# A change to a kernel

A Trainium2 kernel in raw Bass. Each change is traced through the code before it is run; then its result is given, and at the end why.

## The inputs

From the reference program:

~~~python
D_MODEL = 1024
BATCH = 1
SEQ = 512
DEPTH = 1
CHUNK = 64
N_META = 16
N_HEADS = 8
HEAD_DIM = 64
V_HEAD_DIM = 2 * HEAD_DIM
ATT_QK = N_HEADS * 2 * HEAD_DIM
ATT_V = N_HEADS * V_HEAD_DIM
CONV_CH = D_MODEL
CONV_K = 31
D_FF = 2816
FFN_CONV_K = 3
QB = 128
NEG_INF = -1e30
IN_COLS = 2 * ATT_QK + ATT_V + 2 * CONV_CH + 2 * D_MODEL
DEPTH_2 = 2
EXPAND = 2
D_MIX = EXPAND * D_MODEL
D_CONV = D_MIX // 2
D_RET = D_MIX - D_CONV
CONV_GROUPS = 8
CONV_K_2 = 3
RET_HEADS = 8
RET_HEAD_DIM = D_RET // RET_HEADS
CHUNK_2 = 128
ROPE_BASE = 10000.0
NORM_EPS = 1e-6
IN_COLS_2 = 4 * D_CONV + 4 * D_RET
_drawn_inputs = setup_inputs
def setup_inputs(seed=0):
    out = dict(first_inputs(seed))
    for name, value in second_inputs(seed + 1).items():
        if name != "x":
            out[name + "_2"] = value
    return out
def setup_inputs(seed=0):
    import zlib
    import numpy as np
    out = dict(_drawn_inputs(seed))
    spreads = {}
    factors = {'conv_ln_b': 3.718}
    for name, (base, spread) in spreads.items():
        noise = np.random.default_rng([zlib.crc32(name.encode()), seed]).standard_normal(out[name].shape)
        drawn = base * np.exp(spread * noise) if base else spread * noise
        out[name] = __import__('jax').numpy.asarray(drawn.astype(out[name].dtype))
    for name, factor in factors.items():
        out[name] = (out[name] * factor).astype(out[name].dtype)
    return out
~~~

## The kernel

This version passes the check below. Parts that the changes do not touch are left out, as marked.

~~~python
import concourse.bass as bass
from concourse import mybir
from contextlib import ExitStack
P = 128
D = 1024
KT = D // P
SEQ = 512
META = 16
T1 = META + SEQ
ROW = 576
LOW = 256
HIGH = T1 - LOW
CW = 256
NQT = SEQ // P
HD = 64
CHUNK = 64
TAPS = 31
PAD = TAPS - 1
DFF = 2816
FT = DFF // P
FTAPS = 3
FPAD = FTAPS - 1
LAYERS = 2
RH = 8
LAMBDA_INIT = 0.2
NEG = -1e30
TWO_PI = 6.283185307179586
# ... lines 28 to 30 left out
ROUND = 12582912.0
PI_MAX = 3.1415925
B_GLU, B_ATT, B_CO, B_WO, B_FF, B_LAY = 0, 4, 14, 16, 18, 35
LAY_B = 20
LAY_F = 36
LAY_E = 28
FF_B = 6
C_DW, C_FW = 0, 256
C_FB = C_FW + 132
C_SUB = C_FB + 44
C_V = 512
V_CB, V_LW, V_LB, V_MIX, V_FFN, V_PRE, V_ADD = [C_V + 8 * n for n in range(6)] + [C_V + 56]
C_C2 = C_V + 80
ST_MIX, ST_HEADS, ST_LN, ST_FFN, ST_LAY = 0, 1, 5, 6, 7
LAY_ST = 6
LAY_BC = 2
ST_END = ST_LAY + LAYERS * LAY_ST
BC_MIX, BC_LN, BC_FFN, BC_LAY = range(4)
BC_END = BC_LAY + LAYERS * LAY_BC
KINDS = [None, 0, 1, 2, 3]
UNITS = 10
SM_STEPS = 2 * (2 + 3 * 3 + 7)
G_TAPS = 10
A_TAPS = TAPS - G_TAPS
def build(nc, io, out):
    fp32, f32r, i32 = mybir.dt.float32, mybir.dt.float32r, mybir.dt.int32
    ALU, ACT, AX = mybir.AluOpType, mybir.ActivationFunctionType, mybir.AxisListType
    ds = bass.ds
    def rows(w):
        return w.rearrange("(m p) n -> p m n", p=P)
# ... lines 61 to 66 left out
    with ctx:
        def sb(name, shape, dt=fp32, at=None):
            return (at or ctx).enter_context(nc.sbuf_tensor(name, shape, dt))
        def sem(name):
            return ctx.enter_context(nc.semaphore(name))
# ... lines 72 to 78 left out
        ssum = sb("ssum", [P, T1])
        sq = sb("sq", [P, 2, T1])
        nf = sb("nf", [P, 2, T1])
        rb = sb("rb", [P, 2, T1])
        var = sb("var", [P, 10])
        pw = sb("pw", [P, 10])
        minus_half = sb("minus_half", [P, 10])
        neg_lam = sb("neg_lam", [P, 1])
        mx = sb("mx", [P, 2, 2])
        mx3 = sb("mx3", [P, 2, 2])
        es = sb("es", [P, 2, 4])
        eu = sb("eu", [P, UNITS, 4])
        ms = sb("ms", [P, UNITS])
        x3 = sb("x3", [P, 2, META])
        er = sb("er", [P, 2, 2])
        freq = sb("freq", [P, 2])
        pp = sb("pp", [P, 8])
        pp2 = sb("pp2", [P, 8])
        head_ms = sb("head_ms", [P, UNITS])
        lams = sb("lams", [1, 4])
        sub_w = sb("sub_w", [P, 1])
        area = ExitStack()
        with area:
            n_hi = sb("n_hi", [P, KT, ROW], f32r, area)
            n_lo = sb("n_lo", [P, KT, ROW], f32r, area)
            conv_area = ExitStack()
            with conv_area:
                u = sb("u", [P, KT, PAD + T1], fp32, conv_area)
                y = sb("y", [P, KT, T1], fp32, conv_area)
            with ExitStack() as a:
                m_hi = sb("m_hi", [P, KT, ROW], f32r, a)
                m_lo = sb("m_lo", [P, KT, ROW], f32r, a)
                with ExitStack() as c:
                    xs = sb("xs", [P, NQT, D], fp32, c)
                    xm = sb("xm", [META, D], fp32, c)
                    prow = sb("prow", [P, 5, P], fp32, c)
                    lam4 = sb("lam4", [1, 4 * HD], fp32, c)
                    lamw = sb("lamw", [1, 2 * HD], fp32, c)
                with ExitStack() as c:
                    z = sb("z", [P, 4, FPAD + T1], fp32, c)
                    zy = sb("zy", [P, 4, T1], fp32, c)
                    outs = sb("outs", [P, 2, D], fp32, c)
            with ExitStack() as c:
                sb("conv", [P, KT * (PAD + 2 * T1)], fp32, c)
                kT = sb("kT", [P, 2, T1], fp32, c)
                qT = sb("qT", [P, 2, T1], fp32, c)
                v = sb("v", [P, NQT, CW], fp32, c)
                vm = sb("vm", [P, CW], fp32, c)
                ga = sb("ga", [P, KT, T1], fp32, c)
                oT = sb("oT", [P, KT, T1], fp32, c)
                e = sb("e", [P, 2, 2, T1], fp32, c)
# ... lines 130 to 154 left out
        def unit_col(uu):
            hh, kind = uu // 5, KINDS[uu % 5]
            return 8 + hh if kind is None else 4 * hh + kind
        def meta_turned(uu):
            return tr[0:META, 1 if KINDS[uu % 5] == 3 else 0, 3 * P:4 * P]
        acc = [ctx.enter_context(nc.psum_tensor(f"acc{j}", [P, 2, 512], fp32)) for j in range(2)]
        sc = ctx.enter_context(nc.psum_tensor("sc", [P, 2, 512], fp32))
        tr = ctx.enter_context(nc.psum_tensor("tr", [P, 2, 512], fp32))
        def st_at(kb):
            return kb * SEQ - P * (kb * (kb - 1) // 2)
        def ret_at(hh):
            return tr[:, 1 - hh, :]
        def scores_at(kb):
            w = SEQ - kb * P
            return sc[:, kb, 0:w] if kb < 2 else tr[:, 0, (kb - 2) * 256:(kb - 2) * 256 + w]
# ... lines 170 to 177 left out
        s = {n: sem(n) for n in (
            "h_zero pp hv pwh rp2 cbr z_silu cz_silu o_sc obw ld_vec ld_freq xsq_full xsums ld_par "
            "ld_small const_done pads_done pt_full pt_done x_full x_done lam_p lam_s lam_e lam_d "
            "lam_full lam_done pos_f pos_full pos_done trig_s trig_done h_full sq_full ss_full st_sum "
            "st_var st_pow st_bc rb_full nf_full nh_full n_full conv mean_sum mean_all mean_bc "
            "mean_full xc_full t_full su_full uh_full ul_full s_full s_max e_full sm a_full at_psum "
            "at_full o_psum o_full head_sq head_y ya_full m_full mh_full m_done zy0_full ff ffs_full "
# ... lines 185 to 190 left out
            def load(j, b, src, first=False, kt=KT):
                if not first:
                    sp.wait_ge(ld_x[0], 16)
                    sp.wait_ge(lo_full[j], b)
                sp.dma_start(raw[j][:, 0:kt, :], src).then_inc(raw_full[j], 16)
# ... lines 196 to 224 left out
            def feed_forward(b0, c0, m0, n, kt):
                with sp.Fori(0, n) as i:
                    load(0, i + b0, w_up[:, :, ds(i * CW + c0, CW)])
                    load(1, i + b0, w_up[:, :, ds(i * CW + (c0 + DFF), CW)])
                with sp.Fori(0, 2) as i:
                    for j in range(2):
                        load(j, i + (b0 + n), w_dn[:, ds(m0, kt), ds(i * 2 * CW + j * CW, CW)], kt=kt)
# ... lines 232 to 251 left out
        def _(pool):
# ... lines 253 to 271 left out
            def power(r, cols):
                pool.wait_ge(s["st_var"], r + 1)
                pool.tensor_tensor(pw[:, 0:cols], var[:, 0:cols], minus_half[:, 0:cols],
                                   ALU.pow).then_inc(s["st_pow"], 1)
# ... lines 276 to 283 left out
            with pool.Fori(0, 4) as i:
                power(i + ST_HEADS, 10)
                pool.wait_ge(s["conv"], i * (2 * A_TAPS) + (8 * G_TAPS + 2 * A_TAPS))
                for n in range(2):
                    pool.wait_ge(s["mean_all"], i * 2 + n + 1)
# ... lines 289 to 312 left out
        def _(pe):
# ... lines 314 to 333 left out
            def steps_in_turn(kt):
                return [(jj, [k]) for k in range(5) for jj in range(2)] + [(0, range(5, kt)), (1, range(5, kt))]
            def steps_last_late(kt):
                return [(jj, ks) for ks in (range(kt - 2), range(kt - 2, kt)) for jj in range(2)]
            def chunk(j, b, f, x_hi_, x_lo_, width, kt=KT, ready=None, steps=None, e=None):
                for jj, ks in steps(kt) if steps else ((0, range(kt)), (1, range(kt))):
                    last = tile(j, jj, f, b, x_hi_, x_lo_, width, kt, ready=None if jj else ready, part=ks, e=e)
                    if ks[-1] == kt - 1:
                        last.then_inc(acc_full[jj], 1)
            def token_sums(r, srcs, last_col):
                blocks = [q * P for q in range(NQT)] + ([last_col] if last_col else [])
                for n, src in enumerate(srcs):
                    for q, c in enumerate(blocks):
                        last = pe.matmul(sc[:, 0, n * len(blocks) + q:n * len(blocks) + q + 1],
                                         src[:, c:c + P], ones[:, 0:1], start=True, stop=True)
                last.then_inc(s["st_sum"], 1)
# ... lines 350 to 362 left out
            def late_sums(n, m):
                pe.wait_ge(s["ss_full"], n)
                for q in range(NQT):
                    pe.matmul(sc[:, 0, q:q + 1], ssum[:, q * P:(q + 1) * P], ones[:, 0:1], start=q == 0, stop=False)
                pe.wait_ge(s["sq_full"], m)
                for q in range(NQT):
                    last = pe.matmul(sc[:, 0, q:q + 1], sq[:, 1, q * P:(q + 1) * P], ones[:, 0:1], start=False,
                                     stop=q == NQT - 1)
                last.then_inc(s["st_sum"], 1)
# ... lines 372 to 405 left out
            with pe.Fori(0, 4) as i:
                b1 = i * 2 + B_ATT + 1
                f1 = i * 4 + 2 * B_ATT + 2
                def v_block(q):
# ... lines 410 to 416 left out
                    for k in range(KT):
                        for p, (x, w) in enumerate(((n_lo, w_hi), (n_hi, w_hi), (n_hi, w_lo))):
                            last = pe.matmul(dst, x[:, k, c:c + m], w[0][:, k, :],
                                             start=k == 0 and p == 0, stop=k == KT - 1 and p == 2)
                    if q >= NQT - 1:
                        last.then_inc(acc_full[jj], 1)
                done = [0]
                def fill(n):
                    for x in range(done[0], done[0] + n):
                        c, jj, k = x // (2 * KT), x // KT % 2, x % KT
                        last = tile((1, 0, 1)[c], jj, f1 + 1 + c, b1 + (c + 1) // 2, n_hi, n_lo, T1, part=[k])
                        if k == KT - 1:
                            last.then_inc(acc_full[jj], 1)
                    done[0] += n
                unit0 = i * UNITS
                def scores(uu):
                    hh, kind = uu // 5, KINDS[uu % 5]
                    if uu == 0:
                        pe.wait_ge(evac[0], f1 + 1)
                        pe.wait_ge(evac[1], f1 + 1)
                        pe.wait_ge(s["ya_full"], i * 2 + 2)
                    else:
                        pe.wait_ge(s["e_full"], unit0 + uu)
                    if kind is None:
                        pe.wait_ge(s["const_done"], 4)
                    if kind is None:
                        for m in range(2):
                            part = slice(m * HD, (m + 1) * HD)
                            pe.matmul(sc[:, m, CHUNK:CHUNK + META], qT[part, hh, META + 3 * P:T1],
                                      kT[part, hh, 512:T1], start=True, stop=True)
                    for m in range(2):
                        part = slice(m * HD, (m + 1) * HD)
                        if kind is None:
                            last = pe.matmul(sc[0:META, m, 0:META], qT[part, hh, 0:META], kT[part, hh, 0:META],
                                             start=True, stop=True)
                            continue
                        qs = qT[part, hh, META + kind * P:META + (kind + 1) * P]
                        keys = min(META + (kind + 1) * P, 512)
                        last = pe.matmul(sc[:, m, 0:keys], qs, kT[part, hh, 0:keys], start=True, stop=True)
                    last.then_inc(s["s_full"], 1)
                def turn(uu):
                    kind = KINDS[uu % 5]
                    a = e[:, uu % 2, 0]
                    m = META if kind is None else P
                    if kind is None:
                        pe.wait_ge(s["const_done"], 4)
                    pe.wait_ge(s["a_full"], unit0 + uu + 1)
                    if kind == 3:
                        pe.wait_ge(s["o_full"], unit0 + uu)
                    last = pe.transpose(meta_turned(uu)[:, 0:m], a[0:m, 0:META], ident[0:m, 0:m])
                    for q in range(0 if kind is None else kind + 1):
                        last = pe.transpose(tr[:, 0, q * P:(q + 1) * P], a[:, META + q * P:META + (q + 1) * P],
                                            ident[:, :])
                    last.then_inc(s["at_psum"], 1)
                def weigh(uu):
                    hh, kind = uu // 5, KINDS[uu % 5]
                    m = META if kind is None else P
                    hc = slice(hh * P, (hh + 1) * P)
                    if uu == 0:
                        pe.wait_ge(evac[0], f1 + 2)
                        pe.wait_ge(evac[1], f1 + 2)
                    else:
                        pe.wait_ge(s["o_full"], unit0 + uu)
                    pe.wait_ge(s["at_full"], unit0 + uu + 1)
                    n = 0 if kind is None else kind + 1
                    last = pe.matmul(tr[0:m, 1, 0:P], atm[:, 0:m], vm[:, hc], start=True, stop=n == 0)
                    for q in range(n):
                        last = pe.matmul(tr[:, 1, 0:P], at[:, q * P:(q + 1) * P], v[:, q, hc],
                                         start=False, stop=q == n - 1)
                    last.then_inc(s["o_psum"], 1)
                def back():
                    pe.wait_ge(s["o_scaled"], i * 3 + 3)
                    pe.wait_ge(s["const_done"], 4)
                    for hh in range(2):
                        for q in range(NQT):
                            pe.transpose(sc[:, hh, q * P:(q + 1) * P], o_rows[:, hh, q * P:(q + 1) * P], ident[:, :])
                        last = pe.transpose(tr[:, 0, hh * META:(hh + 1) * META], o_meta[:, hh * P:(hh + 1) * P],
                                            ident[0:META, 0:META])
                    last.then_inc(s["o_turned"], 1)
                pe.wait_ge(s["vm_zero"], 4)
                v_block(0)
                scores(0)
                v_block(1)
                v_block(2)
                scores(1)
                v_block(3)
                v_block(4)
                turn(0)
                fill(2)
                weigh(0)
                for uu, (n0, n1) in enumerate(((2, 2), (2, 2), (5, 1), (1, 1), (1, 1), (2, 2), (2, 1), (4, 1)), 2):
                    scores(uu)
                    fill(n0)
                    turn(uu - 1)
                    fill(n1)
                    weigh(uu - 1)
                fill(1)
                turn(UNITS - 1)
                fill(2)
                weigh(UNITS - 1)
                fill(10)
                back()
                fill(3)
                assert done[0] == 3 * 2 * KT
            def g_conv(a, b):
                for x in range(a, b):
                    j, jj, k = x // (2 * KT), x // KT % 2, x % KT
                    last = tile(j, jj, 2 * B_CO - 2 + j, B_CO - 1, n_hi, n_lo, T1, part=[k])
                    if k == KT - 1:
                        last.then_inc(acc_full[jj], 1)
            pe.wait_ge(s["ya_full"], 2 * 4 + 2)
            pe.wait_ge(s["mean_all"], KT + 1)
            for q, c in enumerate([q * P for q in range(NQT)] + [T1 - P]):
                last = pe.matmul(sc[:, 0, q:q + 1], ssum[:, c:c + P], ones[:, 0:1], start=True, stop=True)
            last.then_inc(s["mean_sum"], 1)
            g_conv(0, 2)
            pe.wait_ge(s["mean_v"], 1)
            for q in range(NQT + 1):
                dst = tr[:, 0, q * P:(q + 1) * P] if q < NQT else tr[:, 1, 0:META]
                rhs = ident[:, :] if q < NQT else ident[:, P - META:P]
                last = pe.matmul(dst, var[:, q:q + 1].to_broadcast([P, P]), rhs, start=True, stop=True)
            last.then_inc(s["mean_bc"], 1)
            g_conv(2, 17)
            pe.wait_ge(s["ss_full"], KT)
# ... lines 541 to 556 left out
            def feed_forward(b0, f0, g0, n, kt):
                with pe.Fori(0, n) as i:
                    for j in range(2):
                        chunk(j, i + b0, i * 2 + f0 + j, n_hi, n_lo, T1, ready=("n_full", KT) if j == 0 else None,
                              steps=None if j else steps_in_turn)
                with pe.Fori(0, 2) as i:
                    for j in range(2):
                        chunk(j, i + (b0 + n), i * 2 + (f0 + 2 * n) + j, m_hi, m_lo, SEQ, kt,
                              ready=("gl_full", g0) if j == 0 else None, steps=None if j else steps_last_late)
# ... lines 566 to 572 left out
            with pe.Fori(0, LAYERS) as l:
# ... lines 574 to 595 left out
                def head_pair(i, first):
# ... lines 597 to 599 left out
                    for q in range(NQT):
# ... lines 601 to 603 left out
                        for k in range(KT):
                            for p, (x, w) in enumerate(((s_lo, w_hi), (s_hi, w_hi), (s_hi, w_lo))):
                                last = pe.matmul(acc[jj][:, 0, (q % 2) * CW:(q % 2 + 1) * CW],
                                                 x[:, k, q * P:(q + 1) * P], w[0][:, k, :],
# ... lines 608 to 613 left out
                    def z_steps(a, b):
                        for x in range(a, b):
                            last = tile(1, x // KT, f1 + 3, b1 + 1, s_hi, s_lo, SEQ, part=[x % KT], e=e1 + 2)
                            if x % KT == KT - 1:
                                last.then_inc(acc_full[x // KT], 1)
                    def scores_t(hh):
                        if hh == 0:
                            pe.wait_ge(s["qk_full"], l * 16 + i * 4 + 4)
                        else:
                            pe.wait_ge(s["st_full"], hd0 + 1)
                        for kb in range(NQT):
                            w = SEQ - kb * P
                            dst = scores_at(kb)
                            last = pe.matmul(dst, rk[:, hh, kb * P:(kb + 1) * P], rq[:, hh, kb * P:SEQ],
                                             start=True, stop=True)
                        last.then_inc(s["st_psum"], 1)
# ... lines 630 to 642 left out
                    def turn(hh):
                        pe.wait_ge(s["retm"], hd0 + hh + 1)
                        for q in range(NQT):
                            last = pe.transpose(sc[:, hh, q * P:(q + 1) * P], rq[:, hh, q * P:(q + 1) * P], ident[:, :])
                        last.then_inc(s["turned"], 1)
# ... lines 648 to 695 left out
        def one(ap):
            return ap.rearrange("p o n -> p (o n)")
        def pair(a):
            return a[:, :, :].rearrange("p a n -> p (a n)")[:, 512 - LOW:512 + HIGH]
        @block.scalar
        def _(act):
            def hi(j, b, wait):
                act.wait_ge(raw_full[j], b * 16 + 16)
                if wait is not None:
                    act.wait_ge(wait[0], wait[1])
                act.activation(w_hi[j][:, :, :], raw[j][:, :, :], ACT.Copy).then_inc(hi_full[j], 1)
            def hi_for(j, b, f):
                hi(j, b, (acc_full[1], f - 1))
            def copy_tile(jj, f, dst, func=ACT.Copy, scale=1.0, src=None):
                act.wait_ge(acc_full[jj], f + 1)
                act.activation(dst, pair(acc[jj]) if src is None else src, func, scale=scale).then_inc(evac[jj], 1)
            def square(n, t, src, wait, j=None, width=T1, first=False):
                act.wait_ge(wait[0], wait[1])
                if not first:
                    act.wait_ge(s["ss_full"], n + t - 1)
                act.activation(sq[:, t % 2 if j is None else j, 0:width], src, ACT.Square).then_inc(s["sq_full"], 1)
            def rstd(r, srcs, meta):
                act.wait_ge(s["st_bc"], r + 1)
                for n, src in enumerate(srcs):
                    last = act.activation(rb[:, n, 0:SEQ], src[:, 0, :], ACT.Copy)
                    if meta:
                        last = act.activation(rb[:, n, SEQ:T1], src[:, 1, 0:META], ACT.Copy)
                last.then_inc(s["rb_full"], 1)
            def round_n(idx, width):
                for t in range(KT):
                    act.wait_ge(s["nf_full"], idx + (t + 1))
                    act.activation(n_hi[:, t, 0:width], nf[:, t % 2, 0:width], ACT.Copy).then_inc(s["nh_full"], 1)
            for n, name in enumerate(("lambda_q1", "lambda_k1", "lambda_q2", "lambda_k2")):
                act.dma_start(lam4[:, n * HD:(n + 1) * HD], io[name]).then_inc(s["ld_small"], 16)
            for q in range(NQT + 1):
                c, n = (META + q * P, P) if q < NQT else (0, META)
# ... lines 732 to 745 left out
            def glu(i, f):
                for jj in range(2):
                    copy_tile(jj, f, sq[:, jj, :], ACT.Sigmoid)
                hi_for(0, i + B_GLU + 1, f + 2)
            glu(0, 0)
# ... lines 751 to 755 left out
            for jj in range(2):
                copy_tile(jj, 2 * B_ATT, qT[:, jj, :], scale=HD ** -0.5)
            hi_for(0, B_ATT + 1, 2 * B_ATT + 2)
            def heads(i, last):
                b1 = i * 2 + B_ATT + 1
                f1 = i * 4 + 2 * B_ATT + 2
                unit0 = i * UNITS
                for jj in range(2):
                    copy_tile(jj, f1 - 1, kT[:, jj, :])
                hi_for(1, b1, f1 + 1)
                def exps(uu):
                    kind, r = KINDS[uu % 5], uu % 2
                    m = META if kind is None else P
                    keys = META if kind is None else min(META + (kind + 1) * P, 512)
                    act.wait_ge(s["s_max"], unit0 + uu + 1)
                    if kind is None:
                        act.activation(x3[:, :, :], sc[:, :, CHUNK:CHUNK + META], ACT.Copy).then_inc(s["x3_full"], 1)
                    c = unit_col(uu)
                    for x in range(2):
                        last = act.activation(e[0:m, r, x, 0:keys], sc[0:m, x, 0:keys], ACT.Exp,
                                              bias=mx[0:m, r, x:x + 1], accum_out=eu[0:m, c, x:x + 1])
                        if kind == 3:
                            last = act.activation(e[:, r, x, 512:T1], x3[:, x, :], ACT.Exp,
                                                  bias=mx[:, r, x:x + 1], accum_out=eu[:, c, 2 + x:3 + x])
                    last.then_inc(s["e_full"], 1)
                def copy_at(uu):
                    kind = KINDS[uu % 5]
                    m = META if kind is None else P
                    act.wait_ge(s["at_psum"], unit0 + uu + 1)
                    if kind is not None:
                        n = (kind + 1) * P
                        act.activation(at[:, 0:n], tr[:, 0, 0:n], ACT.Copy)
                    act.activation(atm[0:META, 0:m], meta_turned(uu)[:, 0:m], ACT.Copy).then_inc(s["at_full"], 1)
                def copy_o(uu):
                    hh, kind = uu // 5, KINDS[uu % 5]
                    m = META if kind is None else P
                    dst = o_meta[:, hh * P:(hh + 1) * P] if kind is None else o_rows[:, hh, kind * P:(kind + 1) * P]
                    act.wait_ge(s["o_psum"], unit0 + uu + 1)
                    act.activation(dst, tr[0:m, 1, 0:P], ACT.Copy)
                    act.activation(sq[0:m, 1, 0:P], tr[0:m, 1, 0:P], ACT.Square, scale=P ** -0.5,
                                   accum_out=ms[0:m, unit_col(uu):unit_col(uu) + 1]).then_inc(s["o_full"], 1)
                act.wait_ge(s["vm_zero"], 4)
                exps(0)
                exps(1)
                copy_tile(0, f1, v[:, :, :].rearrange("p (a q) n -> p a (q n)", a=2), src=acc[0][:, :, :])
                copy_tile(1, f1, vm[0:META, :], src=acc[1][0:META, 0, 0:CW])
                copy_at(0)
                copy_o(0)
                hi_for(0, b1 + 1, f1 + 2)
                for uu in range(2, UNITS):
                    if uu % 5 == 4:
                        exps(uu)
                        copy_at(uu - 1)
                    else:
                        copy_at(uu - 1)
                        exps(uu)
                    if uu == UNITS - 1:
                        for jj in range(2):
                            if last:
                                copy_tile(jj, f1 + 2, ga[:, jj, :], ACT.Tanh, scale=0.5)
                            else:
                                copy_tile(jj, f1 + 2, qT[:, jj, :], scale=HD ** -0.5)
                    copy_o(uu - 1)
                    if uu in (3, 5):
                        jj = (uu - 3) // 2
                        copy_tile(jj, f1 + 1, one(ga[:, ds(i * 2 + jj, 1), :]), ACT.Tanh, scale=0.5)
                    if uu == 6:
                        hi_for(1, b1 + 1, f1 + 3)
                copy_at(UNITS - 1)
                copy_o(UNITS - 1)
                hi_for(0, b1 + 2, f1 + 4)
            with act.Fori(0, 3) as i:
                heads(i, False)
            heads(3, True)
            def g_conv(j, f, t):
                for jj in range(2):
                    act.wait_ge(s["ya_full"], t + jj + 3)
                    copy_tile(jj, f, ga[:, t + jj, :], ACT.Tanh, scale=0.5)
            g_conv(1, 2 * B_CO - 3, 2)
            hi_for(1, B_CO - 1, 2 * B_CO - 1)
            act.wait_ge(s["mean_bc"], 1)
            act.activation(rb[:, 1, 0:SEQ], tr[:, 0, :], ACT.Copy)
            act.activation(rb[:, 1, SEQ:T1], tr[:, 1, 0:META], ACT.Copy).then_inc(s["mean_full"], 1)
            for t in range(KT):
                square(0, t, y[:, t, :], (s["xc_full"], t + 1), first=t < 2)
# ... lines 841 to 844 left out
            for t in range(KT):
                act.wait_ge(s["t_full"], t + 1)
                if t >= 2:
                    act.wait_ge(s["ul_full"], t - 1)
                act.activation(sq[:, t % 2, :], nf[:, t % 2, :], ACT.Silu, scale=par[:, V_LW + t:V_LW + t + 1],
                               bias=par[:, V_LB + t:V_LB + t + 1]).then_inc(s["su_full"], 1)
                act.wait_ge(s["su_full"], t + 1)
# ... lines 852 to 860 left out
            def squares_of_h(i, b, f, n, nxt=True, src=h, width=T1):
                for j in range(2):
                    if j == 0 or nxt:
                        hi_for(1 - j, b + j, f + j + 1)
                    for jj in range(2):
                        t = i * 4 + 2 * j + jj
                        act.wait_ge(evac[jj], f + j + 2)
                        act.wait_ge(s["ss_full"], t + (n - 1))
                        act.activation(sq[:, jj, 0:width], one(src[:, ds(t, 1), :]), ACT.Square).then_inc(s["sq_full"], 1)
# ... lines 870 to 874 left out
            def up(b0, f0, g0, n):
                with act.Fori(0, n) as i:
                    f, tl = i * 2 + f0, i * 2 + g0
                    for j in range(2):
                        hi_for(1 - j, i + b0 + j, f + j + 1)
                        for jj in range(2):
                            copy_tile(jj, f + j, z[:, 2 * j + jj, FPAD:])
                        for jj in range(2):
                            c = tl + (jj + j * FT)
                            act.wait_ge(evac[jj], f + j + 2)
                            act.activation(zy[:, 2 * j + jj, :], z[:, 2 * j + jj, FPAD:], ACT.Identity,
                                           scale=par[:, ds(c + (C_FW + 2 * 44), 1)],
                                           bias=par[:, ds(c + C_FB, 1)]).then_inc(s["zy0_full"], 1)
                        if j == 0:
# ... lines 889 to 903 left out
            act.activation(cos[:, :], cos[:, :], ACT.Sin).then_inc(s["trig_done"], 1)
            act.activation(sin[:, :], sin[:, :], ACT.Sin, scale=freq[:, 1:2]).then_inc(s["trig_done"], 1)
            def hi_half(jj, b, f):
                act.wait_ge(raw_full[1], b * 16 + 16)
                act.wait_ge(acc_full[jj], f)
                act.activation(w_hi[1][:, :, jj * P:(jj + 1) * P], raw[1][:, :, jj * P:(jj + 1) * P],
                               ACT.Copy).then_inc(s["half_hi"] if jj == 0 else hi_full[1], 1)
# ... lines 911 to 921 left out
            for l in range(LAYERS):
# ... lines 923 to 925 left out
                for t in range(KT):
                    act.wait_ge(s["h_full"], l * KT + (t + 1))
                    act.activation(s_hi[:, t, :], h[:, t, META:], ACT.Copy,
                                   scale=par[:, ds(l * 8 + (V_PRE + t), 1)]).then_inc(s["nh_full"], 1)
                    act.activation(h2[:, t, :], h[:, t, META:], ACT.Square).then_inc(s["hsq"], 1)
                def head_pair(i, first):
# ... lines 932 to 939 left out
                    def square_sums(hh):
                        act.wait_ge(s["ro_psum"], hd0 + hh + 1)
                        for q in range(NQT):
                            last = act.activation(sq[:, hh, q * P:(q + 1) * P], ret_at(hh)[:, q * P:(q + 1) * P],
                                                  ACT.Square, accum_out=es[:, hh, q:q + 1])
                        last.then_inc(s["ret"], 1)
# ... lines 946 to 962 left out
                with act.Fori(0, 4) as i:
# ... lines 964 to 966 left out
                    for jj in range(2):
                        act.wait_ge(evac_b[jj], l * 8 + i + 5)
                        act.activation(cy[:, jj, :], cp[:, jj, FPAD:], ACT.Copy,
                                       scale=par[:, ds(l * 24 + i * 2 + (C_C2 + 16 + jj), 1)]).then_inc(s["cy0_full"], 1)
                    hi_for(1, b1 + 1, f1 + 3)
                    hi_for(0, b1 + 2, f1 + 4)
# ... lines 973 to 997 left out
            for q in range(NQT):
# ... lines 999 to 1001 left out
                act.activation(outs[:, q % 2, :].rearrange("p (a n) -> p a n", a=2), (tr if q % 2 else acc[0])[:, :, :],
                               ACT.Copy, scale=pw[:, q:q + 1]).then_inc(s["o_sc"], 1)
        @block.vector
        def _(dve):
            def lo(j, b):
                dve.wait_ge(hi_full[j], b + 1)
                dve.tensor_tensor(w_lo[j][:, :, :], raw[j][:, :, :], w_hi[j][:, :, :].bitcast(fp32),
                                  ALU.subtract).then_inc(lo_full[j], 1)
            def start_sum(n):
                dve.memset(ssum[:, :], 0.0).then_inc(s["ss_zero"], 1)
            def add_square(n, t, wait, j, width=T1):
                dve.wait_ge(wait[0], wait[1])
                dve.wait_ge(s["ss_zero"], ss_now[0])
                if ss_now[0] > 1 or not isinstance(t, int) or t:
                    dve.wait_ge(s["ss_full"], n + t)
                dve.tensor_tensor(ssum[:, 0:width], ssum[:, 0:width], sq[:, j, 0:width],
                                  ALU.add).then_inc(s["ss_full"], 1)
            ss_now = [0]
            def mean_square(r, cols, scale, eps):
                dve.wait_ge(s["st_sum"], r + 1)
                dve.tensor_scalar(var[:, 0:cols], sc[:, 0, 0:cols], scale, eps, ALU.mult,
                                  ALU.add).then_inc(s["st_var"], 1)
            def normalise(r, idx, weight, c0, width):
                dve.wait_ge(s["rb_full"], r + 1)
                def rest(t):
                    dve.wait_ge(s["nh_full"], idx + (t + 1))
                    dve.tensor_tensor(n_lo[:, t, 0:width], nf[:, t % 2, 0:width],
                                      n_hi[:, t, 0:width].bitcast(fp32), ALU.subtract).then_inc(s["n_full"], 1)
# ... lines 1030 to 1038 left out
            def column(c):
                return par[:, ds(c, 1)] if not isinstance(c, int) else par[:, c:c + 1]
            def x_sums(q):
                n = P if q < NQT else META
                dve.wait_ge(s["xsq_full"], q + 1)
                dve.tensor_reduce(ssum[:, q * P:q * P + n],
                                  (sq, nf)[q % 2].rearrange("p a n -> p (a n)")[:, 0:KT * n].rearrange("p (t n) -> p n t", n=n),
                                  AX.X, ALU.add).then_inc(s["xsums"], 1)
# ... lines 1047 to 1066 left out
            def tap(t, k, before, first=False):
                src = one(u[:, ds(t, 1), k:k + T1])
                dst = one(y[:, ds(t, 1), :])
                w = par[:, ds(t + (C_DW + 8 * k), 1)]
                if before is not None:
                    dve.wait_ge(s["conv"], before)
                if first:
                    dve.tensor_scalar(dst, src, w, par[:, ds(t + V_CB, 1)], ALU.mult, ALU.add).then_inc(s["conv"], 1)
                else:
                    dve.scalar_tensor_tensor(out=dst, in0=src, scalar=w, in1=dst, op0=ALU.mult,
                                             op1=ALU.add).then_inc(s["conv"], 1)
            def early_taps(i, a, b):
                for m in range(a, b):
                    tap(i * 2 + m % 2, TAPS - 1 - m // 2, None if m < 2 else i * (2 * G_TAPS) + (m - 1), m < 2)
# ... lines 1081 to 1093 left out
            def glu(i, taps):
                f = i * 2 + 2 * B_GLU
                lo(1, i + B_GLU)
                if taps:
                    for jj in range(2):
                        dve.wait_ge(evac[jj], f + 1)
                    early_taps(i - 1, 0, 12)
                lo(0, i + B_GLU + 1)
                if taps:
                    early_taps(i - 1, 12, 2 * G_TAPS)
# ... lines 1104 to 1108 left out
            with dve.Fori(1, 4) as i:
                glu(i, True)
            lo(1, B_ATT)
            for jj in range(2):
                dve.wait_ge(evac[jj], 2 * B_ATT + 1)
            early_taps(3, 0, G_TAPS)
            lo(0, B_ATT + 1)
            early_taps(3, G_TAPS, 2 * G_TAPS)
            dve.wait_ge(s["lam_full"], 1)
            dve.tensor_copy(neg_lam[:, :], sc[:, 1, 0:1]).then_inc(s["ya_full"], 2)
            dve.wait_ge(s["ya_full"], 2)
            with dve.Fori(0, 4) as i:
                b1 = i * 2 + B_ATT + 1
                f1 = i * 4 + 2 * B_ATT + 2
                unit0 = i * UNITS
                sm0 = i * SM_STEPS
                steps = [0]
                taps = [0]
                def conv(n):
                    for m in range(taps[0], taps[0] + n):
                        tap(i * 2 + m % 2, A_TAPS - 1 - m // 2,
                            None if m < 2 else i * (2 * A_TAPS) + (8 * G_TAPS + m - 1))
                    taps[0] += n
                def step(ins):
                    steps[0] += 1
                    ins.then_inc(s["sm"], 1)
                def settle():
                    dve.wait_ge(s["sm"], sm0 + steps[0])
                conv(2)
                for uu in range(UNITS):
                    kind, r = KINDS[uu % 5], uu % 2
                    m = META if kind is None else P
                    end = META if kind is None else META + (kind + 1) * P
                    keys = min(end, 512)
                    dve.wait_ge(s["s_full"], unit0 + uu + 1)
                    c = unit_col(uu)
                    if kind is not None:
                        step(dve.memset(sc[0:CHUNK, :, end - CHUNK:keys], NEG))
                        if kind == 3:
                            dve.wait_ge(s["x3_full"], i * 2 + uu // 5 + 1)
                            step(dve.memset(x3[0:CHUNK, :, :], NEG))
                        settle()
                    if kind == 3:
                        step(dve.tensor_reduce(mx3[:, 0, :], sc[:, :, 0:512], AX.X, ALU.max, negate=True))
                        step(dve.tensor_reduce(mx3[:, 1, :], x3[:, :, :], AX.X, ALU.max, negate=True))
                        settle()
                        dve.tensor_tensor(mx[:, r, :], mx3[:, 0, :], mx3[:, 1, :], ALU.min).then_inc(s["s_max"], 1)
                    else:
                        dve.tensor_reduce(mx[0:m, r, :], sc[0:m, :, 0:keys], AX.X, ALU.max,
                                          negate=True).then_inc(s["s_max"], 1)
                    conv((1, 2, 3, 3, 4)[uu % 5])
                    dve.wait_ge(s["e_full"], unit0 + uu + 1)
                    if kind == 3:
                        step(dve.tensor_tensor(eu[:, c, 0:2], eu[:, c, 0:2], eu[:, c, 2:4], ALU.add))
                        settle()
                    step(dve.reciprocal(er[0:m, r, 1:2], eu[0:m, c, 1:2]))
                    settle()
                    step(dve.tensor_scalar(er[0:m, r, 0:1], eu[0:m, c, 0:1], er[0:m, r, 1:2], neg_lam[0:m, :],
                                           ALU.mult, ALU.mult))
                    settle()
                    dve.scalar_tensor_tensor(out=e[0:m, r, 0, 0:end], in0=e[0:m, r, 1, 0:end], scalar=er[0:m, r, 0:1],
                                             in1=e[0:m, r, 0, 0:end], op0=ALU.mult, op1=ALU.add).then_inc(s["a_full"], 1)
                    if uu == 0:
                        lo(1, b1)
                    if uu == 2:
                        lo(0, b1 + 1)
                    if uu == 7:
                        lo(1, b1 + 1)
                for hh in range(2):
                    g_t = one(ga[:, ds(i * 2 + hh, 1), :])
                    dve.wait_ge(evac[hh], f1 + 3)
                    dve.tensor_scalar(g_t, g_t, 1.0, sub_w[:, :], ALU.add, ALU.mult).then_inc(s["gs"], 1)
                conv(3)
                dve.wait_ge(s["o_full"], unit0 + UNITS)
                dve.tensor_tensor(head_ms[:, :], eu[:, :, 0:1].rearrange("p u o -> p (u o)"),
                                  eu[:, :, 0:1].rearrange("p u o -> p (u o)"), ALU.mult).then_inc(s["s0sq"], 1)
                dve.wait_ge(s["s0sq"], i + 1)
                dve.scalar_tensor_tensor(out=var[:, :], in0=head_ms[:, :], scalar=1e-6, in1=ms[:, :], op0=ALU.mult,
                                         op1=ALU.add).then_inc(s["st_var"], 1)
                lo(0, b1 + 2)
                conv(1)
                dve.wait_ge(s["st_pow"], i + ST_HEADS + 1)
                dve.tensor_tensor(o_meta[:, 0:2 * P].rearrange("p (h n) -> p h n", n=P),
                                  o_meta[:, 0:2 * P].rearrange("p (h n) -> p h n", n=P),
                                  pw[0:META, 8:10].rearrange("p (h o) -> p h o", o=1).to_broadcast([META, 2, P]),
                                  ALU.mult).then_inc(s["o_scaled"], 1)
                for hh in range(2):
                    rows_h = o_rows[:, hh, 0:SEQ].rearrange("p (q n) -> p q n", n=P)
                    dve.tensor_tensor(rows_h, rows_h,
                                      pw[:, 4 * hh:4 * hh + 4].rearrange("p (q o) -> p q o", o=1).to_broadcast([P, NQT, P]),
                                      ALU.mult).then_inc(s["o_scaled"], 1)
                conv(2 * A_TAPS - taps[0])
                assert steps[0] == SM_STEPS and taps[0] == 2 * A_TAPS
                dve.wait_ge(s["gs"], i * 2 + 2)
                dve.wait_ge(s["o_turned"], i + 1)
                for hh in range(2):
                    o_t, g_t = one(oT[:, ds(i * 2 + hh, 1), :]), one(ga[:, ds(i * 2 + hh, 1), :])
                    dve.tensor_tensor(o_t[:, 0:META], tr[:, 0, hh * META:(hh + 1) * META], g_t[:, 0:META], ALU.mult)
                    dve.tensor_tensor(o_t[:, META:], sc[:, hh, :], g_t[:, META:], ALU.mult).then_inc(s["ya_full"], 1)
            lo(1, B_CO - 1)
            dve.wait_ge(s["mean_sum"], 1)
            dve.tensor_scalar(var[:, 0:5], sc[:, 0, 0:5], 1.0 / D, None, ALU.mult).then_inc(s["mean_v"], 1)
            start_sum(1)
            ss_now[0] = 1
            dve.wait_ge(s["mean_full"], 1)
            for t in range(KT):
                dve.tensor_tensor(y[:, t, :], y[:, t, :], rb[:, 1, :], ALU.subtract).then_inc(s["xc_full"], 1)
                if t:
                    add_square(0, t - 1, (s["sq_full"], t), (t - 1) % 2)
            add_square(0, KT - 1, (s["sq_full"], KT), 1)
            mean_square(BC_LN, 5, 1.0 / D, 1e-5)
            lo(0, B_CO)
            dve.wait_ge(s["rb_full"], BC_LN + 1)
            def rest_u(t):
                dve.wait_ge(s["uh_full"], t + 1)
                dve.tensor_tensor(n_lo[:, t, 0:T1], sq[:, t % 2, :], n_hi[:, t, 0:T1].bitcast(fp32),
                                  ALU.subtract).then_inc(s["ul_full"], 1)
# ... lines 1226 to 1234 left out
            with dve.Fori(0, 2) as i:
                for j in range(2):
                    f = i * 2 + 2 * B_CO + j
                    lo(1 - j, i + B_CO + j)
                    for jj in range(2):
                        t = i * 4 + 2 * j + jj
                        dve.wait_ge(acc_full[jj], f + 1)
                        dve.scalar_tensor_tensor(out=nf[:, jj, :], in0=one(ga[:, ds(t, 1), :]), scalar=1.0,
                                                 in1=pair(acc[jj]), op0=ALU.add, op1=ALU.mult).then_inc(evac[jj], 1)
                        dve.wait_ge(evac[jj], f + 2)
# ... lines 1245 to 1251 left out
            def add_to_h(i, b, f, n=None, nxt=True, c0=0):
                for j in range(2):
                    if j == 0 or nxt:
                        lo(1 - j, b + j)
                    for jj in range(2):
                        h_t = one(h[:, ds(i * 4 + 2 * j + jj, 1), c0:])
                        dve.wait_ge(acc_full[jj], f + j + 1)
                        dve.tensor_tensor(h_t, acc[jj][:, 0, :] if c0 else pair(acc[jj]), h_t, ALU.add).then_inc(evac[jj], 1)
                    if n is not None:
                        for jj in range(2):
                            t = i * 4 + 2 * j + jj
                            add_square(n, t, (s["sq_full"], t + (n + 1)), jj)
# ... lines 1264 to 1270 left out
            def up(b0, g0, n):
                with dve.Fori(0, n) as i:
                    tl = i * 2 + g0
                    for j in range(2):
                        lo(1 - j, i + b0 + j)
                        for k in (1, 0):
                            for jj in range(2):
# ... lines 1278 to 1306 left out
            def t_step(ins):
                trig[0] += 1
                ins.then_inc(s["trig"], 1)
                dve.wait_ge(s["trig"], trig[0])
# ... lines 1311 to 1326 left out
            def lo_half(jj, l):
                dve.wait_ge(*((s["half_hi"], l + 1) if jj == 0 else (hi_full[1], l * LAY_B + B_LAY + 1)))
                c = slice(jj * P, (jj + 1) * P)
                dve.tensor_tensor(w_lo[1][:, :, c], raw[1][:, :, c], w_hi[1][:, :, c].bitcast(fp32),
                                  ALU.subtract).then_inc(s["half_lo"] if jj == 0 else lo_full[1], 1)
# ... lines 1332 to 1377 left out
                    def rotate(jj, f, dst, before, bank, read, n):
                        x, t2 = acc[jj][:, bank, :], nf[:, jj, 0:SEQ]
                        if before is not None:
                            dve.wait_ge(s["qk_full"], before)
                        dve.wait_ge(acc_full[jj], f + 1)
                        dve.tensor_tensor(t2[HD:P], x[0:HD], sin[0:HD, :], ALU.mult)
                        dve.tensor_tensor(t2[0:HD], x[HD:P], sin[HD:P, :], ALU.mult)
                        dve.tensor_tensor(dst[:, jj, :], x[:, :], cos[:, :], ALU.mult).then_inc(read[jj], 1)
                        dve.wait_ge(read[jj], n)
                        dve.tensor_tensor(dst[:, jj, :], dst[:, jj, :], t2, ALU.add).then_inc(s["qk_full"], 1)
# ... lines 1388 to 1416 left out
                    def scale_z(jj):
                        dve.wait_ge(acc_full[jj], f1 + 4)
                        dve.tensor_tensor(rk[:, jj, :], acc[jj][:, 0, :], rp[:, :], ALU.mult).then_inc(evac[jj], 1)
# ... lines 1420 to 1513 left out
            def weigh(a, b):
                for t in range(a, b):
                    dve.tensor_scalar(ob[:, t, :], ob[:, t, :], par[:, V_ADD + 16 + t:V_ADD + 17 + t], None,
                                      ALU.mult).then_inc(s["obw"], 1)
# ... lines 1518 to 1526 left out
NAMES = ["x", "meta_tokens", "norm_mix_w", "w_in", "lambda_q1", "lambda_k1", "lambda_q2", "lambda_k2", "subln_w",
# ... lines 1528 to 1530 left out
def constants():
    import numpy as np
    half = P // 2
    inv = (1.0 / np.power(np.float32(10000.0), np.arange(half, dtype=np.float32) / np.float32(half))).astype(np.float32)
    freq = np.stack([np.tile(inv, 2), np.repeat(np.float32([1.0, -1.0]), half)], axis=1)
    log_gamma = np.log1p(-np.exp2(-5.0 - np.arange(RH)))
    gap = np.arange(SEQ)[None, :] - np.arange(P)[:, None]
    decay = np.where(gap >= 0, np.exp(log_gamma[:, None, None] * np.maximum(gap, 0)), 0.0) * P ** -0.5
    return {"freq": freq.astype(np.float32), "decay": decay.astype(np.float32)}
def kernel(**inputs):
# ... lines 1541 to 1546 left out
    for name, value in given.items():
        a = np.ascontiguousarray(value)
        arrays[f"in_{name}"] = a
        io[name] = nc.dram_tensor(f"in_{name}", a.shape, mybir.dt.from_np(a.dtype), kind="ExternalInput").ap()
    out = nc.dram_tensor("out_0", (1, SEQ, D), mybir.dt.float32, kind="ExternalOutput").ap()
# ... lines 1552 to 1555 left out
~~~

## The check

Each version is built for the chip and then run in the instruction-level simulator with its race detector on. The run must end, and the outputs must be finite and agree with the reference within bounds. A version can fail by a data race, a semaphore race, a deadlock, NaN or inf, wrong values, a read of memory that it has not written, or a refusal by the build. The simulator fills memory that was never written with NaN and refuses most reads of bytes that still belong to an earlier tile.

## Change 1, to the kernel above

~~~diff
--- before.py
+++ after.py
@@ -97,6 +97,7 @@
         head_ms = sb("head_ms", [P, UNITS])
         lams = sb("lams", [1, 4])
         sub_w = sb("sub_w", [P, 1])
+        sb("to_the_phase_of_w", [P, 32])
         area = ExitStack()
         with area:
             n_hi = sb("n_hi", [P, KT, ROW], f32r, area)
@@ -504,7 +505,7 @@
                 turn(0)
                 fill(2)
                 weigh(0)
-                for uu, (n0, n1) in enumerate(((2, 2), (2, 2), (5, 1), (1, 1), (1, 1), (2, 2), (2, 1), (4, 1)), 2):
+                for uu, (n0, n1) in enumerate(((2, 2), (2, 3), (5, 1), (1, 2), (1, 1), (2, 2), (2, 2), (4, 1)), 2):
                     scores(uu)
                     fill(n0)
                     turn(uu - 1)
@@ -514,9 +515,9 @@
                 turn(UNITS - 1)
                 fill(2)
                 weigh(UNITS - 1)
-                fill(10)
+                fill(8)
                 back()
-                fill(3)
+                fill(2)
                 assert done[0] == 3 * 2 * KT
             def g_conv(a, b):
                 for x in range(a, b):
@@ -1156,7 +1157,7 @@
                     else:
                         dve.tensor_reduce(mx[0:m, r, :], sc[0:m, :, 0:keys], AX.X, ALU.max,
                                           negate=True).then_inc(s["s_max"], 1)
-                    conv((1, 2, 3, 3, 4)[uu % 5])
+                    conv((3, 2, 3, 3, 4)[uu % 5])
                     dve.wait_ge(s["e_full"], unit0 + uu + 1)
                     if kind == 3:
                         step(dve.tensor_tensor(eu[:, c, 0:2], eu[:, c, 0:2], eu[:, c, 2:4], ALU.add))
@@ -1178,15 +1179,14 @@
                     g_t = one(ga[:, ds(i * 2 + hh, 1), :])
                     dve.wait_ge(evac[hh], f1 + 3)
                     dve.tensor_scalar(g_t, g_t, 1.0, sub_w[:, :], ALU.add, ALU.mult).then_inc(s["gs"], 1)
-                conv(3)
+                conv(6)
                 dve.wait_ge(s["o_full"], unit0 + UNITS)
                 dve.tensor_tensor(head_ms[:, :], eu[:, :, 0:1].rearrange("p u o -> p (u o)"),
                                   eu[:, :, 0:1].rearrange("p u o -> p (u o)"), ALU.mult).then_inc(s["s0sq"], 1)
                 dve.wait_ge(s["s0sq"], i + 1)
                 dve.scalar_tensor_tensor(out=var[:, :], in0=head_ms[:, :], scalar=1e-6, in1=ms[:, :], op0=ALU.mult,
                                          op1=ALU.add).then_inc(s["st_var"], 1)
-                lo(0, b1 + 2)
-                conv(1)
+                conv(2)
                 dve.wait_ge(s["st_pow"], i + ST_HEADS + 1)
                 dve.tensor_tensor(o_meta[:, 0:2 * P].rearrange("p (h n) -> p h n", n=P),
                                   o_meta[:, 0:2 * P].rearrange("p (h n) -> p h n", n=P),
@@ -1197,6 +1197,7 @@
                     dve.tensor_tensor(rows_h, rows_h,
                                       pw[:, 4 * hh:4 * hh + 4].rearrange("p (q o) -> p q o", o=1).to_broadcast([P, NQT, P]),
                                       ALU.mult).then_inc(s["o_scaled"], 1)
+                lo(0, b1 + 2)
                 conv(2 * A_TAPS - taps[0])
                 assert steps[0] == SM_STEPS and taps[0] == 2 * A_TAPS
                 dve.wait_ge(s["gs"], i * 2 + 2)
~~~

### Trace

1. The hunks in order.
 - Hunk 1: `sb("to_the_phase_of_w", [P, 32])`, 128 bytes per partition of SBUF before `area`; no reader or writer.
 - Hunk 2: the `fill` pairs for uu = 3, 5, 8 become (2,3), (1,2), (2,2). This moves PE matmul steps into `acc[0]`/`acc[1]` relative to `scores`, `turn` and `weigh`.
 - Hunk 3: `fill(10)` becomes `fill(8)`, and `fill(3)` becomes `fill(2)`.
 - Hunk 4: `conv((1, ...))` becomes `conv((3, ...))` for uu%5 == 0; touches `y`, `s["conv"]`.
 - Hunk 5: `conv(3)` becomes `conv(6)`, `conv(1)` becomes `conv(2)`; `lo(0, b1 + 2)` leaves its place.
 - Hunk 6: `lo(0, b1 + 2)` comes back after the `o_scaled` multiplies; touches `w_lo[0]`, `lo_full[0]`.

2. Hunk 1. A growth of 128 bytes shifts everything after it by a multiple of 32 bytes. Alignment for fp32 holds. The full total cannot be formed because allocations are left out; the growth is small. No instruction names the buffer.

3. Hunk 4 and 5, tap counts. A_TAPS = 31 - 10 = 21, so 42 taps per trip. New: 2 at the start, then per head 3+2+3+3+4 = 15, twice is 30, giving 32; `conv(6)` gives 38; `conv(2)` gives 40; the last call does 2. The assert `taps[0] == 2 * A_TAPS` holds. Steps of `sm` are unaltered.

4. Are the regrouped taps still ordered? Tap m waits `s["conv"]` at i*42 + 80 + m - 1, which covers tap m-2, the last writer of the same `y` tile. The bound goes with m and not with the place of the call, so regrouping leaves it intact. At uu = 0, taps 2, 3, 4 wait for 81, 82, 83 with i = 0, all from earlier DVE instructions. The pool waits for i*42 + 122, the full trip, after `power`. The DVE's own wait on `st_pow` comes after `st_var`, and `power` precedes the pool's conv wait, so no circle arises.

5. Hunk 6. `lo(0, b1 + 2)` waits on `hi_full[0]`, from `hi_for(0, b1 + 2, f1 + 4)`, the ACT's last item in `heads`, which needs `acc_full[1]` at f1+3. That is the count after tile f1+2 with jj = 1, so step x = 31. `back()` waits for `o_scaled`, now issued before this `lo`. The move loosens `back()` and adds no wait to it. The matmuls reading `w_lo[0]` for b1+2 belong to the next trip, or after the last trip to `g_conv`.

6. Hunk 2 and 3, the total. Old: 2 + (4+4+6+2+2+4+3+5 = 30) + 1 + 2 + 10 + 3 = 48. New: 2 + (4+5+6+3+2+4+4+5 = 33) + 1 + 2 + 8 + 2 = 48. The assert 3*2*8 = 48 holds, so the build does not stop there.

7. What each step x computes. `c, jj, k = x // 16, x // 8 % 2, x % 8`. Steps 0-7 are tile f1+1 in `acc[0]`, 8-15 f1+1 in `acc[1]`, 16-23 f1+2 in `acc[0]`, 24-31 f1+2 in `acc[1]`, 32-39 f1+3 in `acc[0]`, 40-47 f1+3 in `acc[1]`. The first step of each eight restarts the accumulator, so it has to follow the evacuation of the previous tile from that `acc[jj]`. The body of `tile` is left out. That the evac counter carries an offset of one shows in `weigh`, which waits for f1+2 for v, tile f1, and in the DVE wait `evac[hh]` at f1+3 for the `ga` tile f1+1.

8. New positions (steps done) by hand:
 - before uu=2: 2.
 - uu=2: scores(2), 4, turn(1), 6, weigh(1).
 - uu=3: scores(3), 8, turn(2), 11, weigh(2).
 - uu=4: scores(4), 16, turn(3), 17, weigh(3).
 - uu=5: scores(5), 18, turn(4), 20, weigh(4).
 - uu=6: 21, turn(5), 22, weigh(5).
 - uu=7: 24, turn(6), 26, weigh(6).
 - uu=8: 28, turn(7), 30, weigh(7).
 - uu=9: scores(9), 34, turn(8), 35, weigh(8).
 - then 36, turn(9), 38, weigh(9), 46, back, 48.

9. Step x = 16 now comes between turn(3) and weigh(3). It needs tile f1+1 out of `acc[0]`. The ACT does that at uu = 3 after `copy_o(2)`, which needs weigh(2), already issued. Its weights need `lo(0, b1 + 1)`, done at the end of the DVE's uu = 2. No circle.

10. Step x = 24 now comes between turn(6) and weigh(6). It needs `copy_tile(1, f1 + 1)`, at ACT uu = 5 after `copy_o(4)`, which needs weigh(4). That was issued two rounds earlier. It closes too.

11. Step x = 32: what frees `acc[0]` from tile f1+2? Only `copy_tile(jj, f1 + 2, ...)` with jj = 0, under `if uu == UNITS - 1` on the ACT. At uu = 9, 9 % 5 == 4, so the ACT runs `exps(9)`, then `copy_at(8)`, then that copy. `copy_at(8)` starts with `act.wait_ge(s["at_psum"], unit0 + 9)`, and the increment to unit0 + 9 comes from turn(8).

12. On the PE, uu = 9 is scores(9), fill(4), turn(8). The new fill(4) runs steps 30, 31, 32, 33. Step 32 is before turn(8). So the PE waits for `evac[0]` at f1+4, the ACT stands at `copy_at(8)` waiting for turn(8), and turn(8) is behind step 32 in the PE's program order. The Trainium skill states that matmuls start in program order and that the ScalarE queue is strict FIFO, so neither side can pass its blocked instruction.

13. Did the previous version have this circle? Its positions at uu = 9 were 27, then 31 before turn(8), 32 after it. Step 32 fell into `fill(1)` after weigh(8). By then `copy_at(8)` could run and both tiles of f1+2 were complete. The old schedule stops exactly at the boundary; the new one is two steps over before turn(8).

14. Could another engine break the circle? The DVE increments `evac` only in phases after this loop, and in the attention trip it issues no evacuation. Nobody else raises `at_psum`. If `tile` held no evac wait for part=[0], step 32 would overwrite f1+2 before the ACT reads it, a race instead; the single accumulator per jj makes that wait necessary in code that passed, and the count is independent of timing.

15. Weighing. Space, tap counts, the moved `lo` and the boundaries at 16 and 24 all close. The boundary at 32 makes PE and ACT wait on each other in the first trip, i = 0, on every schedule. The forecast is a deadlock; a race on `acc[0]` remains only if the unseen `tile` does not wait.

Verdict before the run: it deadlocks (chance of passing: 3 in 100).

### Result

The version deadlocked.

~~~text
DeadlockException: Deadlock detected!
simulate(): machine quiescent with 44 timeline(s) still parked — deadlock:
  core 0 I-1595: parked on SemWait { wait: SyncWait { sync_type: semaphore, id: 108, ant_name: Some("evac0"), wait_mode: sem_ge_reg, wait_value: None, wait_reg: Some("PE_tmp_1592") }, receive_overhead_ns: 29 }
  core 0 I-1613: parked o
~~~

## Trying a fix

Steps 11 and 12 found this circle: the message's `SemWait` on `evac0`, with its value in `PE_tmp_1592`, is the PE's side; the rest is cut. At most two matmul steps fit before `turn(8)`. The other two belong after it, keeping later positions.

~~~diff
--- before.py
+++ after.py
@@ -506,5 +506,5 @@
                 fill(2)
                 weigh(0)
-                for uu, (n0, n1) in enumerate(((2, 2), (2, 3), (5, 1), (1, 2), (1, 1), (2, 2), (2, 2), (4, 1)), 2):
+                for uu, (n0, n1) in enumerate(((2, 2), (2, 3), (5, 1), (1, 2), (1, 1), (2, 2), (2, 2), (2, 3)), 2):
                     scores(uu)
                     fill(n0)
~~~

Thirty steps precede uu = 9, so fill(2) ends with step 31 and turn(8) follows. It frees copy_at(8) and then both f1+2 copies, which need no weigh(8), so steps 32 to 34 can run before weigh(8). The total stays 48. Their weights depend on hi_for at uu = 6 and lo at uu = 7, both already reachable. The main remaining risk is a left-out line tied to the moved lo(0, b1 + 2), or a race that the deadlock hid; both look small. Chance of passing: 88 in 100.

The patched version passed the check.

The run confirms that the patched schedule ends with correct outputs and no reported race; the patched version was not run on a chip. The patch cures the fault at its source and keeps the new positions elsewhere. It gives up two matmul steps between `scores(9)` and `turn(8)`. Another place is ACT, where the jj = 0 copy of tile `f1 + 2` could precede `copy_at(8)`. No hunk was tested alone.

## Why change 1 failed

A step that restarts `acc[jj]` may precede a PE instruction only if the ACT copy freeing that accumulator does not depend on that instruction, be it through its own wait, through an earlier wait in ACT's order or through another engine. Here the wait is the earlier one in `copy_at(8)`. The rule follows from the program order of both engines. Before change 1 the restart came after `turn(8)` and `weigh(8)`, behind everything the copy waited for.

A chip would hang too (not run): the Trainium skill's pages give matmuls starting in program order and a strict FIFO for ScalarE.

The trace in hindsight. The forecast was right. Steps 11 and 12 decided it, resting on the count in step 8, which recounts. Step 13 also holds: the old positions were 27, 31 and 32.

Step 14 overreaches with "The DVE increments `evac` only in phases after this loop": parts of the DVE's earlier code, `glu` among them, are left out, so this is unproven. Its point for the attention trip stands on the printed lines.

The wait inside the left-out `tile` was an inference in step 12. The deadlock settles it in favour of a wait and against the race that step 14 kept open. The patched version's pass agrees with steps 9 and 10, since it keeps the early restarts at steps 16 and 24.

To carry over. When accumulator steps are moved earlier between other PE work, find each step that restarts an accumulator and check that the copy freeing it does not stand, in the copying engine's order, at or behind a wait that needs, directly or through another engine, PE work that now comes after the restart.
